# A change to a kernel

A Trainium2 kernel in raw Bass. Each change is traced through the code before it is run; then its result is given, and at the end why.

## The inputs

From the reference program:

~~~python
D_MODEL = 2048
BATCH = 1
SEQ = 256
DEPTH = 1
BRANCH_WIDTH = 1024
N_BRANCH = 3
GLA_HEADS = 4
GLA_DK = 128
GLA_DV = 256
GLA_RANK = 16
GLA_TAU = 16.0
GLA_CHUNK = 64
SWA_Q_HEADS = 16
SWA_KV_HEADS = 2
SWA_HEAD_DIM = 64
SWA_WINDOW = 128
MOBA_HEADS = 8
MOBA_HEAD_DIM = 128
MOBA_BLOCK = 256
MOBA_TOPK = 3
MOBA_Q_CHUNK = 16
DEEPNORM_ALPHA = (2 * DEPTH) ** 0.25
DEEPNORM_BETA = (8 * DEPTH) ** -0.25
LN_EPS = 1e-5
RMS_EPS = 1e-6
IN_SPLITS = (
    GLA_HEADS * GLA_DK, GLA_HEADS * GLA_DK, GLA_HEADS * GLA_DV, GLA_RANK, BRANCH_WIDTH,
    SWA_Q_HEADS * SWA_HEAD_DIM, SWA_KV_HEADS * SWA_HEAD_DIM, SWA_KV_HEADS * SWA_HEAD_DIM, BRANCH_WIDTH,
    MOBA_HEADS * MOBA_HEAD_DIM, MOBA_HEADS * MOBA_HEAD_DIM, MOBA_HEADS * MOBA_HEAD_DIM, BRANCH_WIDTH,
    N_BRANCH * D_MODEL,
)
VALUE_SEGMENTS = (2, 7, 11)
D_IN = sum(IN_SPLITS)
_first_inputs = first_inputs
_narrow_inputs = first_inputs
MIX_WIDTH = D_MODEL
CONV_CH = MIX_WIDTH // 2
CONV_GROUPS = 8
CHUNK = 64
def setup_inputs(seed=0):
    out = dict(first_inputs(seed))
    for name, value in second_inputs(seed + 1).items():
        if name != "x":
            out[name + "_2"] = value
    for name, value in third_inputs(seed + 2).items():
        if name != "x":
            out[name + "_3"] = value
    return out
def setup_inputs(seed=0):
    import zlib
    import numpy as np
    out = dict(_drawn_inputs(seed))
    spreads = {}
    factors = {'swa_sinks': 3.647, 'b_i_3': 6.288}
    for name, (base, spread) in spreads.items():
        noise = np.random.default_rng([zlib.crc32(name.encode()), seed]).standard_normal(out[name].shape)
        drawn = base * np.exp(spread * noise) if base else spread * noise
        out[name] = __import__('jax').numpy.asarray(drawn.astype(out[name].dtype))
    for name, factor in factors.items():
        out[name] = (out[name] * factor).astype(out[name].dtype)
    return out
~~~

## The kernel

This version passes the check below. Parts that the changes do not touch are left out, as marked.

~~~python
import math
from contextlib import ExitStack, contextmanager
import concourse.bass as bass
from concourse import mybir
import numpy as np
F32 = mybir.dt.float32
F32R = mybir.dt.float32r
I32 = mybir.dt.int32
ALU = mybir.AluOpType
ACT = mybir.ActivationFunctionType
AX = mybir.AxisListType.X
ds = bass.ds
P = 128
S = 256
D = 2048
KT = D // P
CH = 2
TW = 512
RING = 4
AHEAD = RING - 1
# ... lines 21 to 35 left out
CONV_W, SHORT_W, GD_H = 31, 4, 8
# ... lines 37 to 58 left out
R_CM = R_GLAG + 1
T_GDNW = 2
R_ALL = 64
# ... lines 62 to 67 stand in the diff
    BA, BA_OUT, GATES, CUM = 0, 8, 10, 14
    SHORT, BUILD, INVERSE, VALUES, OUT, CONV = 48, (92, 108), (118, 130), (124, 138), 142, 150
    def head(h):
        return Slots.BUILD[h // 4] + 2 * (h % 4)
class Count:
    def __init__(self):
        self.n, self.i, self.per = {}, None, {}
    def now(self, sem, k=0):
        v = self.n.get(sem, 0)
        self.n[sem] = v + k
        return v if self.i is None else v + self.i * self.per[sem]
    def next(self, sem, k=1):
        self.now(sem, k)
        return self.now(sem)
# ... lines 82 to 91 left out
class Section:
    def __init__(self, n, chunks, first, tiles, u0):
        self.n, self.chunks, self.first, self.tiles, self.u0 = n, chunks, first, tuple(tiles), u0
    def more(self, it):
        return it * (2 * self.chunks // RING)
    def chunk(self, u, c):
        return self.first + (u ^ self.u0) * self.chunks + c
# ... lines 99 to 101 left out
def plan_weights():
    first = [("aqk", 2), ("av", 2), ("bq", 2), ("bkv", 1), ("cqk", 4), ("cv", 2), ("ag", 2), ("bg", 2),
# ... lines 104 to 109 left out
    tiles, plan, widths, landed, u0 = [0, 0], {}, [], [], 0
    for name, n in order:
        chunks = {"down2": D_FF2 // P // CH, "down3": D_FF3 // P // CH}.get(name, KT // CH)
        plan[name] = Section(n, chunks, len(widths), tiles, u0)
        total = n * (chunks + BW // P // CH) if name == "merge" else n * chunks
        for c in range(total):
            widths.append(WIDTHS.get(name, TW))
            before = landed[-RING] if len(landed) >= RING else 0
# ... lines 118 to 125 left out
def tiles_of(eng, sec, unroll=False, opens=False, closes=False):
    n, a, b = sec.n, sec.u0, 1 - sec.u0
    pairs = n // 2 - closes
    alone = pairs if unroll else min(1, pairs) if opens else 0
    if pairs - alone == 1:
        alone = pairs
    for i in range(alone):
        yield 2 * i, a, i
        yield 2 * i + 1, b, i
    if alone < pairs:
        with eng.Fori(alone, pairs) as i:
            yield 2 * i, a, i
            yield 2 * i + 1, b, i
    if closes:
        yield 2 * pairs, a, pairs
        yield 2 * pairs + 1, b, pairs
    if n % 2:
        yield n - 1, a, pairs
def build(nc, I, out):
    plan, widths, landed = plan_weights()
    ctx = ExitStack()
    with ctx:
# ... lines 148 to 156 left out
        w_hi = sb("w_hi", [P, RING, CH, TW], F32R)
        w_lo = sb("w_lo", [P, RING, CH, TW], F32R)
        xT_at = free[0]
        x_both = sb("x_both", [P, KT, 2, S], F32R)
        x_hi, x_lo = x_both[:, :, 0], x_both[:, :, 1]
        xT = sb("xT", [P, 2 * KT, S], at=xT_at)
        xtok_at = free[0]
        xtok = sb("xtok", [P, 2, D])
        xtok_r = sb("xtok_r", [P, 2, D], F32R, xtok_at)
        ln_at = free[0]
        ln_gb = sb("ln_gb", [P, 2, D])
# ... lines 168 to 193 left out
        ps = ctx.enter_context(nc.psum_tensor("ps", [P, 8, 512], F32))
# ... lines 195 to 205 left out
        eps_ln, eps_rms, one, eps_diff = cols(0, 1), cols(1, 1), cols(2, 1), cols(3, 1)
# ... lines 207 to 211 left out
        stat = cols(72, 64)
        nmax, rsum, rinv, esink = ([cols(at + k, 4) for at in (136, 432)] for k in (0, 4, 8, 12))
        tokc = cols(160, 128)
# ... lines 215 to 218 left out
        w_used = [sem(f"w_used{s}") for s in range(RING)]
# ... lines 220 to 225 left out
        par_landed, ln_landed = sem("par_landed"), sem("ln_landed")
        out_written = sem("out_written")
        iotas, ident_ready = sem("iotas"), sem("ident_ready")
        dve_order, act_order = sem("dve_order"), sem("act_order")
        table_ready, tableT_ready, table_zeroed = sem("table_ready"), sem("tableT_ready"), sem("table_zeroed")
        xTp_ready, xTp_used = sem("xTp_ready"), sem("xTp_used")
        x_cols = sem("x_cols")
        half_done = sem("half_done")
        var_ready, std_ready, rstd_ready = sem("var_ready"), sem("std_ready"), sem("rstd_ready")
# ... lines 235 to 393 left out
        def _(sp):
# ... lines 395 to 397 left out
            def load(g, more, pieces):
                if g >= RING:
                    sp.wait_ge(lo_ready[g % RING], g // RING + more)
# ... lines 401 to 415 left out
            def parameters(c):
                if c == RING:
                    sp.wait_ge(table_zeroed, 1)
                if c < RING:
                    return
                for dst, src in params[5 * (c - RING):5 * (c - RING) + 5]:
                    sp.dma_start(dst, src).then_inc(par_landed, 16)
# ... lines 423 to 437 left out
            for j in range(4):
                for b in range(3):
                    gate_at, branch_at = C_MG + b * D + j * TW, j * TW
                    for c in range(MERGE):
                        g, more = sec.first + b * MERGE + c, j * (3 * MERGE // RING)
# ... lines 443 to 446 left out
                        if b == 0 and c == 2:
                            sp.wait_ge(tile_free[sec.u0], sec.tiles[sec.u0] + 3 * j)
# ... lines 449 to 451 left out
            tile_loads("wo", I["w_o"], 0)
            w = I["w_in_2"]
            sp.dma_start(ba_w, w[:, C_BA2:C_BA2 + 16].rearrange("(k p) c -> p k c", p=P)).then_inc(ba_landed, 16)
# ... lines 455 to 458 left out
            tile_loads("wout2", I["w_out_2"], 0, order=MIXED2)
            tile_loads("gu", I["w_gate_up_2"], 0, second=D_FF2)
            tile_loads("down2", I["w_down_2"], 0)
# ... lines 462 to 471 left out
            tile_loads("va", w, C_VA, 384)
            tile_loads("om", w, C_OM, 384)
# ... lines 474 to 484 stand in the diff
        posy = area(2048 + 3 * P, P)
        @block.gpsimd
# ... lines 487 to 494 left out
        def _(pe):
            n = Count()
            def products(out, left, right, start, stop):
                first = pe.matmul(out, left[0], right[0], start=start, stop=False)
                pe.matmul(out, left[0], right[1], start=False, stop=False)
# ... lines 500 to 506 stand in the diff
                    if opens is not None:
                        normed, base = opens
                        if not normed and c in (2, 4):
                            transpose_x(range(c + 2, c + 4), normed)
                        pe.wait_ge(xTp_used, base + c + 1)
                    chunk(g + c, more)
                    x = src(c, s)
                    if kind == "wide":
                        for k in range(CH):
                            for e in range(width // P):
                                first = pe.matmul(ps[:, at + e, :], w_hi[:, s, k, e * P:(e + 1) * P],
                                                  x_both[:, c * CH + k].rearrange("p h s -> p (h s)"), start=(c == 0 and k == 0), stop=False)
                                if k == 0 and e == 0:
                                    first.then_inc(w_used[(g + c - 1) % RING], 1)
                        if turning:
                            transpose_x(range(c + 1, c + 3), True)
                        for k in range(CH):
                            for e in range(width // P):
                                last = pe.matmul(ps[:, at + e, 0:S], w_lo[:, s, k, e * P:(e + 1) * P], x_hi[:, c * CH + k, :],
                                                 start=False, stop=(c == chunks - 1 and k == CH - 1))
# ... lines 527 to 545 stand in the diff
                        for e in range(width // P if kind == "F" else 2):
                            go, end = c == 0 and k == 0, c == chunks - 1 and k == CH - 1
                            if kind == "F":
                                out, go = ps[:, 2 * u + e // 2, (e % 2) * S:(e % 2) * S + S], go and e % 2 == 0
                                end = end and (e % 2 == 1 or e == width // P - 1)
                                wv = [v[:, s, k, e * P:(e + 1) * P] for v in (w_hi, w_lo)]
                                first, last = products(out, wv, [v[:, k, :] for v in x], go, end)
                            else:
                                out = ps[:, 2 * u + e, 0:width]
                                wv = [v[:, s, k, 0:width] for v in (w_hi, w_lo)]
                                first, last = products(out, [v[:, k, e * P:(e + 1) * P] for v in x], wv, go, end)
                            if k == 0 and e == 0 and g + c > 0:
                                first.then_inc(w_used[(g + c - 1) % RING], 1)
                        if c == chunks - 1 and k == CH - 1:
                            last.then_inc(tile_done[u], 1)
                        if side is not None and (halves or k == CH - 1):
# ... lines 562 to 573 stand in the diff
            def project_opening(name, normed=True, side=None, kind="F"):
                sec, base = plan[name], n.now(xTp_used)
                if normed:
                    pe.wait_ge(tile_free[sec.u0], sec.tiles[sec.u0])
                    keep_clock(sec.u0, 8)
                    transpose_x(range(2), normed)
                    keep_clock(sec.u0, 2)
                else:
                    transpose_x(range(4), normed)
                for t, u, it in tiles_of(pe, sec, side is not None, opens=True):
                    first = isinstance(t, int) and t == 0
# ... lines 585 to 587 left out
            def in_parts(parts):
                n.now(y_part, 4)
                def src(c, s):
                    pe.wait_ge(y_part, parts[c])
                    at = MIXED2[c] * CH
                    return [v[:, at:at + CH, :] for v in (y_hi, y_lo)]
                return src
            def project_pieces(name, ops, side=None):
# ... lines 596 to 600 left out
                for c in range(sec.chunks):
                    g = sec.first + c
                    chunk(g, 0)
                    for k in range(CH):
                        x = [v[:, c * CH + k, :] for v in (x_hi, x_lo)]
                        banks = set()
                        for kind, col, m, bank, at in ops:
                            w = [v[:, g % RING, k, col:col + m] for v in (w_hi, w_lo)]
                            for e in range(1 if kind == "F" else 2):
                                go = c == 0 and k == 0 and bank not in banks
                                end = c == sec.chunks - 1 and k == CH - 1 and (kind, col, e) == closes[bank]
                                if kind == "F":
                                    first, last = products(ps[0:m, bank, at:at + S], w, x, go, end)
                                else:
                                    first, last = products(ps[:, bank, at + e * m:at + e * m + m],
                                                           [v[:, e * P:(e + 1) * P] for v in x], w, go, end)
                                if not banks and k == 0 and g > 0:
                                    first.then_inc(w_used[(g - 1) % RING], 1)
                                banks.add(bank)
                    if c == sec.chunks - 1:
                        last.then_inc(tile_done[u], 1)
                    if side is not None and c % 2:
# ... lines 623 to 630 stand in the diff
                    for k in range(2):
                        for t in range(2):
                            last = pe.transpose(ps[:, 4 + g % 4, k * S + t * P:k * S + (t + 1) * P].bitcast(F32R),
                                                xtok_r[:, t, (2 * g + k) * P:(2 * g + k + 1) * P], ident_r[:])
                    last.then_inc(xTp_ready, 1)
            def attention_steps(seq):
                at = {k: n.now(k) for k in (logits_used, o_used, probs_ready, probsT_out)}
# ... lines 638 to 688 left out
            def inputs_of(A):
                if A.kind == "swa":
                    pe.wait_ge(root_ready, n.next(root_ready, 2))
# ... lines 692 to 769 left out
            def spread_scales(k, src, heads, at):
                pe.wait_ge(sq3_ready, k + 1)
                pe.wait_ge(o_used, n.now(o_used))
# ... lines 773 to 786 left out
            def first_mixers():
# ... lines 788 to 840 left out
                pe.wait_ge(sq_ready, n.next(sq_ready))
# ... lines 842 to 1018 left out
            hidden = lambda c, s: (h_hi[:, s], h_lo[:, s])
# ... lines 1020 to 1022 left out
            pe.wait_ge(xTp_used, n.now(xTp_used))
# ... lines 1024 to 1051 left out
            for j in range(4):
                for b in range(3):
                    it, g, more = 3 * j + b, sec.first + b * MERGE, j * (3 * MERGE // RING)
                    pe.wait_ge(tile_free[gate], sec.tiles[gate] + it)
                    tile("T", gate, g, more, sec.chunks, stationary(x_hi, x_lo), TW)
# ... lines 1057 to 1060 left out
                    tile("T", branch, g + sec.chunks, more, MERGE - sec.chunks, stationary(y1_hi, y1_lo, 8 * b), TW)
            def merged(c, s):
                if c == 2 and n.now(m_turned, 1) == 0:
# ... lines 1064 to 1079 stand in the diff
            project("vm", "T", width=384, side=side)
            project("qkc", "F", side=side)
            project("vc", "T", side=side)
            project("qka", "F", side=side)
            project("va", "T", width=384, side=side)
            project("om", "F", width=384, side=side)
            def mixed(c, s):
# ... lines 1087 to 1096 stand in the diff
            def link(ins):
                ins.then_inc(act_order, 1)
                act.wait_ge(act_order, n.next(act_order))
            for c in range(4):
                act.dma_start(xtok[:, :, c * TW:(c + 1) * TW], I["x"].rearrange("(t p) c -> p t c", p=P)[:, :, c * TW:(c + 1) * TW])\
                   .then_inc(x_landed[c], 16)
            def split(g, more=0, rows=None):
                s, width = g % RING, TW
                if isinstance(more, int):
                    g, more = g + more * RING, 0
                    if g >= len(widths):
                        return
                    width = widths[g]
                act.wait_ge(w_landed[s], landed[g] + more * 16)
                if g >= RING:
                    act.wait_ge(w_used[s], g // RING + more)
                last = act.activation(w_hi[:, s, :, 0:width], ring[:, s, :, 0:width], ACT.Copy)
# ... lines 1114 to 1132 stand in the diff
                def before(c):
                    if t is None:
                        if 0 < c < 3:
                            take_x(range(2 * c + 2, 2 * c + 4))
                    elif c in (0, 1):
                        take_x(range(2 * c, 2 * c + 2))
                    elif c in (3, 5):
# ... lines 1140 to 1143 left out
            def prime_hidden(name):
                for c in range(AHEAD):
                    s = (plan[name].first + c) % RING
                    act.activation(h_hi[:, s], hid[:, c * CH:(c + 1) * CH, :], ACT.Copy).then_inc(h_primed_hi, 1)
            def take_x(groups):
                for g in groups:
                    act.wait_ge(xTp_ready, n.next(xTp_ready))
                    act.activation(x_hi[:, 2 * g:2 * g + 2, :], ps[:, 4 + g % 4, :].rearrange("p (a s) -> p a s", a=2), ACT.Copy)\
                       .then_inc(xh_ready, 1)
            def load_ln(g, b):
                act.dma_start(ln_gb[:, 0, :], g.to_broadcast([P, D])).then_inc(ln_landed, 16)
                act.dma_start(ln_gb[:, 1, :], b.to_broadcast([P, D])).then_inc(ln_landed, 16)
# ... lines 1156 to 1164 left out
            def exp_steps(seq):
# ... lines 1166 to 1170 left out
                for s in range(4 * len(seq) + (8 if late else 6)):
                    g, u = (s - 2) // 4, (s - 2) % 4
                    if u < 2 and 0 <= g < len(seq):
# ... lines 1174 to 1178 left out
                        for t, (c0, c1) in enumerate(((0, P), (P, 384))):
# ... lines 1180 to 1184 left out
                            sums = {} if A.kind == "mlstm" else {"accum_out": rsum[e][:, k:k + 1]}
                            last = act.activation(A.p[:, u, c0:c1], A.sm[:, u, c0:c1], ACT.Exp,
                                                  bias=nmax[e][:, k:k + 1], **sums)
# ... lines 1188 to 1197 left out
            def third_mixers():
# ... lines 1199 to 1204 left out
                act.activation(t_ef, t_ef, ACT.Ln, bias=one).then_inc(log_ready, 1)
# ... lines 1206 to 1216 left out
                act.wait_ge(o_used, n.next(o_used, len(first_pairs) + mls.pairs))
# ... lines 1218 to 1259 left out
            def first_mixers():
# ... lines 1261 to 1264 left out
                act.activation(a_e[:, 0], a_e[:, 0], ACT.Ln, bias=one).then_inc(gla_act, 1)
# ... lines 1266 to 1294 left out
            def roots(dst, heads, scale, eps):
                for g in range(heads // 2):
                    act.wait_ge(ss_ready, n.next(ss_ready))
# ... lines 1298 to 1306 stand in the diff
                    take_x(range(2 * g, 2 * g + 2))
            def at_start(t):
                taken = opening(None)
                def before(c):
                    if t == 0:
                        taken(c)
                    elif c == 6:
# ... lines 1314 to 1339 left out
            for j in range(4):
                for b in range(3):
                    g, more = sec.first + b * MERGE + AHEAD, j * (3 * MERGE // RING)
                    for c in range(sec.chunks):
                        if c + AHEAD == sec.chunks - 1:
                            new = g - AHEAD + sec.chunks
                            act.wait_ge(lo_ready[new % RING], new // RING + more)
# ... lines 1347 to 1354 left out
                    for c in range(sec.chunks, MERGE):
                        split(g + c, more)
            def before_wo(c):
                if c == 2:
                    take_merged(3)
                if c == 4:
                    act.wait_ge(stage_over, 1)
# ... lines 1362 to 1369 stand in the diff
                sec = plan[name]
                for t, u, it in tiles_of(act, sec, opens=True, closes=True):
                    if isinstance(t, int) and t == sec.n - 2:
                        act.wait_ge(tile_free[1 - sec.u0], sec.tiles[1 - sec.u0] + 2)
                        prime_hidden("down2")
                    splits(sec, u, it, before=opening(t))
# ... lines 1376 to 1395 left out
            def second_mixers():
                for at in range(1000):
                    if at == 12:
# ... lines 1399 to 1401 left out
                        act.activation(t_e, t_e, ACT.Ln, bias=one).then_inc(gate_act, 1)
# ... lines 1403 to 1408 left out
                    for f in range(2):
                        if at == (90, 106)[f]:
                            act.wait_ge(sums2_ready, 3 + f)
                            act.activation(t_ln[:, f].rearrange("p w t c -> p (w t c)"), ps[:, 7, 16 * f:16 * f + 16], ACT.Ln,
                                           bias=eps_rms).then_inc(ln2_ready, 1)
# ... lines 1414 to 1442 left out
            def output_step(at):
# ... lines 1444 to 1454 left out
                if at == 9:
                    for half in range(2):
                        act.wait_ge(vn_mm, 5 + half)
                        r = d_osq[:, 4 * half:4 * half + 4].rearrange("p a s -> p (a s)")
                        act.activation(r, flat(4 + 2 * half), ACT.Ln, bias=eps_rms, scale=1.0 / (P * P)).then_inc(os_act, 1)
# ... lines 1460 to 1504 left out
            sec = plan["wout2"]
            def norm_rows(c):
                if c == 6:
                    act.wait_ge(stage_over, 2)
# ... lines 1509 to 1523 stand in the diff
                act.wait_ge(kif_landed, 32)
                act.activation(kif_hi[:], kif_w, ACT.Copy).then_inc(kif_hi_ready, 1)
            side = third_mixers()
            for t, u, it in tiles_of(act, plan["qkm"], True):
                splits(plan["qkm"], u, it, before=opening(t, third_rows), side=side if t else None)
            pass_by("qi", "vm", "qkc", "vc", "qka", "va", unroll=True, side=side)
            sec = plan["om"]
            for t, u, it in tiles_of(act, sec, True):
                splits(sec, u, it, side=side)
                act.wait_ge(tile_done[u], sec.taken(t)[1])
                act.activation(e_gate[:, 3 * t:3 * t + 3, :].rearrange("p a s -> p (a s)"),
                               ps[:, 2 * u:2 * u + 2, :].rearrange("p a s -> p (a s)")[:, 0:3 * S],
                               ACT.Sigmoid).then_inc(tile_free[u], 1)
# ... lines 1537 to 1544 stand in the diff
                    act.wait_ge(hid_ready, 2)
                    prime_hidden("down3")
                splits(sec, u, it, before=opening(t))
# ... lines 1548 to 1552 left out
                act.wait_ge(relu_done, t + 1)
                act.activation(hid[:, ds(4 * t, 4), :].rearrange("p a s -> p (a s)"), v, ACT.Square)\
                   .then_inc(hid_ready, 1)
# ... lines 1556 to 1563 stand in the diff
            def link(ins):
                ins.then_inc(dve_order, 1)
                dve.wait_ge(dve_order, n.next(dve_order))
# ... lines 1567 to 1570 left out
            def stt(o, a, s, b, op0, op1, **kw):
                return dve.scalar_tensor_tensor(o, a, s, b, op0, op1, **kw)
# ... lines 1573 to 1613 left out
            def split(g, more=0, rows=None):
                s, width = g % RING, TW
                if isinstance(more, int):
                    g, more = g + more * RING, 0
                    if g >= len(widths):
                        return
                    width = widths[g]
                dve.wait_ge(hi_ready[s], g // RING + 1 + more)
                last = tt(w_lo[:, s, :, 0:width], ring[:, s, :, 0:width], w_hi[:, s, :, 0:width].bitcast(F32), ALU.subtract)
                if rows is not None:
                    last = tt(h_lo[:, s], hid[:, rows:rows + CH, :], h_hi[:, s].bitcast(F32), ALU.subtract)
                last.then_inc(lo_ready[s], 1)
            def splits(sec, u, it, hidden=False, before=None, side=None, every=1, halves=False, final=False):
                for c in range(AHEAD, AHEAD + sec.chunks):
                    if before is not None:
# ... lines 1629 to 1635 stand in the diff
            def pass_by(*names, side=None, every=1):
                for name in names:
                    for t, u, it in tiles_of(dve, plan[name]):
                        splits(plan[name], u, it, side=side, every=every)
            def opening(t, name):
                def before(c):
# ... lines 1642 to 1651 left out
            def prime_hidden(name, times):
                for c in range(AHEAD):
                    s = (plan[name].first + c) % RING
                    dve.wait_ge(h_primed_hi, AHEAD * times + c + 1)
                    tt(h_lo[:, s], hid[:, c * CH:(c + 1) * CH, :], h_hi[:, s].bitcast(F32), ALU.subtract)\
                        .then_inc(h_primed, 1)
            def take_x(groups):
                for g in groups:
                    dve.wait_ge(xh_ready, n.next(xh_ready))
                    lo, hi = (v[:, 2 * g:2 * g + 2, :] for v in (x_lo, x_hi))
                    tt(lo, ps[:, 4 + g % 4, :].rearrange("p (a s) -> p a s", a=2), hi.bitcast(F32), ALU.subtract).then_inc(xTp_used, 1)
            def split_y(y, a, b):
                link(dve.tensor_copy(y_hi[:, a:b], y[:, a:b]))
                tt(y_lo[:, a:b], y[:, a:b], y_hi[:, a:b].bitcast(F32), ALU.subtract).then_inc(y_part, 1)
                dve.wait_ge(y_part, n.next(y_part))
# ... lines 1667 to 1685 left out
            def attention_steps(seq, scale, mask, y):
# ... lines 1687 to 1700 left out
                def lowered(g, u):
# ... lines 1702 to 1708 left out
                    else:
# ... lines 1710 to 1721 left out
                        stt(sm, ps[:, 4 + u, 0:384], scale(A), added, ALU.mult, ALU.add).then_inc(logits_used, 1)
# ... lines 1723 to 1732 left out
                def weights(g, u):
# ... lines 1734 to 1736 left out
                    if A.kind == "diff":
# ... lines 1738 to 1743 left out
                        stt(p0[:, P:384], p1[:, P:384], r[:, 3:4], p0[:, P:384], ALU.mult, ALU.add).then_inc(probs_ready, 1)
# ... lines 1745 to 1770 left out
                    if u < 2 and 0 <= g < len(seq) and (u == 1 or seq[g][0].outs == 2):
                        weights(g, u)
                    yield
# ... lines 1774 to 1797 stand in the diff
                    if t < sec.n - 1:
                        dve.wait_ge(tile_done[u], sec.tiles[u] + it + 1)
                        stt(xv, xv, ALPHA, ps[:, 2 * u:2 * u + 2, :], ALU.mult, ALU.add).then_inc(tile_free[u], 1)
                        dve.wait_ge(tile_free[u], sec.tiles[u] + it + 1)
                        dve.bn_stats(stat[:, 32 + 6 * t:38 + 6 * t], xv[:, 0])
                        dve.bn_stats(tokc[:, 6 * t:6 * t + 6], xv[:, 1])
# ... lines 1804 to 1824 stand in the diff
                for k in range(SHORT_W):
                    last = dve.tensor_copy(mcw[:, k, :].rearrange("p (a t) -> p a t", a=2),
                                           colp[:, 0:6, R_CM + 2 * k:R_CM + 2 * k + 2].rearrange("p t a -> p a t"))
# ... lines 1828 to 1847 left out
                stt(t_ef, t_lf, -1.0, t_lf, ALU.mult, ALU.min).then_inc(pre_ready, 1)
# ... lines 1849 to 1851 left out
                dve.tensor_reduce(lam[:, 0:2], lam_prod, AX, ALU.add).then_inc(lam_sum, 1)
# ... lines 1853 to 1902 left out
                dve.reciprocal(t_root[:, 0:12], t_root[:, 0:12]).then_inc(scale_ready, 1)
# ... lines 1904 to 1961 left out
            def lo_part3(k, a, b):
                dve.wait_ge(y3_hi, k)
                tt(y_lo[:, a:b], y3[:, a:b], y_hi[:, a:b].bitcast(F32), ALU.subtract).then_inc(y_part, 1)
            def first_mixers():
                yield
                dve.wait_ge(gla_mm, 1)
                for h in range(G_H):
                    tsc(a_b[:, h], ps[:, 4 + h // 2, (h % 2) * S:(h % 2 + 1) * S], colp[:, h, R_GLAB:R_GLAB + 1], ALU.add)\
                        .then_inc(dve_order, 1)
                dve.wait_ge(dve_order, n.next(dve_order, G_H))
                yield
                stt(a_e[:, 0], a_b, -1.0, a_b, ALU.mult, ALU.min).then_inc(gla_vec, 1)
# ... lines 1974 to 1992 left out
                def level_factors(lv):
                    half = 1 << lv
                    before, after = sides(a_b, lv)
# ... lines 1996 to 1998 left out
                    tt(right, after, mid, ALU.subtract).then_inc(gla_vec, 1)
# ... lines 2000 to 2053 left out
                dve.wait_ge(root_ready, n.next(root_ready, 2))
# ... lines 2055 to 2079 left out
            def at_start(t):
                def before(c):
# ... lines 2082 to 2156 left out
            def before_wo(c):
# ... lines 2158 to 2165 left out
            def hidden_up(name):
                sec = plan[name]
                for t, u, it in tiles_of(dve, sec, opens=True, closes=True):
# ... lines 2169 to 2171 left out
                    halves = whole(u ^ sec.u0, t + 1)
                    if u == sec.u0:
                        halves.then_inc(tile_free[u], 1)
                    else:
                        halves.then_inc(up_whole, 1)
# ... lines 2177 to 2179 left out
            def second_mixers():
                wide = wide_conv()
# ... lines 2182 to 2219 left out
            def wide_conv():
                for f in range(2):
                    for p in range(2):
                        before = n.now(wide_order, 2 * CONV_W)
                        for k in range(CONV_W):
                            for e in range(2):
# ... lines 2226 to 2229 left out
                                else:
                                    dve.wait_ge(wide_order, before + 2 * (k - 1) + e + 1)
# ... lines 2232 to 2234 left out
                        dve.wait_ge(wide_order, before + 2 * CONV_W)
            def narrow_step(at):
                if at == 0:
                    dve.wait_ge(ba_hi_ready, 1)
                    tt(ba_lo[:], ba_w, ba_hi[:].bitcast(F32), ALU.subtract).then_inc(ba_ready, 1)
# ... lines 2240 to 2242 left out
                if at == Slots.GATES:
# ... lines 2244 to 2246 left out
                    stt(t_e, t_ba, -1.0, t_ba, ALU.mult, ALU.min).then_inc(gate_pre, 1)
                if at == Slots.CUM:
# ... lines 2249 to 2251 left out
                    stt(t_g, t_x, -1.0, t_A.unsqueeze(1).to_broadcast([P, 2, 8]), ALU.mult, ALU.mult).then_inc(g_ready, 1)
# ... lines 2253 to 2268 left out
            def head_gates(f):
# ... lines 2270 to 2276 left out
                stt(t_gl[:, :, r], t_ln[:, f, 1], -0.5, t_lb[:, :, r], ALU.mult, ALU.add).then_inc(keys_ready, 1)
                dve.wait_ge(keys_ready, f + 1)
            def decays(h):
# ... lines 2280 to 2283 left out
                stt(dt[:, :, S:384], x[:, :, P:S], t_gk[:, 1, h:h + 1], causalT[:, S:384].unsqueeze(1).to_broadcast([P, 2, P]),
                    ALU.subtract, ALU.add).then_inc(dt_ready, 1)
# ... lines 2286 to 2331 left out
            def output_step(at):
# ... lines 2333 to 2335 left out
                if at == 2:
                    dve.wait_ge(vn_mm, 2)
                    dve.wait_ge(vb_ready, 2)
                    tt(d_vb[:, 1], d_vb[:, 1], flat(6), ALU.subtract).then_inc(vb_cut, 1)
# ... lines 2340 to 2347 left out
                if at == 10:
                    dve.wait_ge(os_act, 4)
                    stt(rows(8, 12), rows(8, 12), t_gw, root(0), ALU.mult, ALU.mult).then_inc(y2_done, 1)
# ... lines 2351 to 2362 left out
            def low_part(a, b, count):
                dve.wait_ge(y2_hi, count)
                tt(y_lo[:, a:b], y2[:, a:b], y_hi[:, a:b].bitcast(F32), ALU.subtract).then_inc(y_part, 1)
            def conv_norm_step(at):
                if at == 3:
                    dve.wait_ge(norm_mm, 1)
                    stt(c_acc, ps[:, 4:5, 0:S].to_broadcast([P, 8, S]), -1.0 / 1024, c_acc, ALU.mult, ALU.add).then_inc(norm_vec, 1)
# ... lines 2370 to 2416 left out
            for t, u, it in tiles_of(dve, sec, True):
                splits(sec, u, it, side=side)
# ... lines 2419 to 2422 left out
            layer_norm("wout3")
            for t, u, it in tiles_of(dve, plan["up3"], opens=True, closes=True):
                if isinstance(t, int) and t == plan["up3"].n - 2:
# ... lines 2426 to 2434 stand in the diff
    "gdn_dt_bias_2", "gdn_norm_w_2", "w_out_2", "ln1_g_2", "ln1_b_2", "w_gate_up_2", "w_down_2", "ln2_g_2",
    "ln2_b_2", "w_in_3", "conv_m_3", "b_i_3", "b_f_3", "m_norm_g_3", "lam_q1_3", "lam_k1_3", "lam_q2_3", "lam_k2_3",
# ... lines 2437 to 2457 left out
~~~

## The check

Each version is built for the chip and then run in the instruction-level simulator with its race detector on. The run must end, and the outputs must be finite and agree with the reference within bounds. A version can fail by a data race, a semaphore race, a deadlock, NaN or inf, wrong values, a read of memory that it has not written, or a refusal by the build. The simulator fills memory that was never written with NaN and refuses most reads of bytes that still belong to an earlier tile. The race detector takes semaphore waits and drains, with what follows from them, as order. Queue order serves between TensorE's matmuls and transposes, except in the row-tile case below; on another engine it does not order a compute instruction's write after an earlier compute instruction's read, whatever the distance. It also counts as data races, when nothing orders them, two engines on one PSUM bank and 32-partition quadrant, reads included; two matmuls from different row tiles of one tiling mode into one bank and quadrant; and two Pool instructions in which different Q7 cores both read or both write the same 16 partitions, the cores being counted from each operand's start partition. A wait on an engine's compute instruction covers its earlier compute instructions. Most reads of SBUF or PSUM bytes last written under another tensor's name are refused, padding included.

## Change 1, to the kernel above

~~~diff
--- before.py
+++ after.py
@@ -62,6 +62,7 @@
 MERGE = KT // CH + BW // P // CH
 WIDTHS = {"bkv": 2 * P, "va": 384, "vm": 384, "om": 384}
 W_KIF = 64 + 8 + 12
+LATE, LAST = 3, 4
 MIXED = (0, 1, 2, 6, 7, 3, 4, 5)
 MIXED2 = (4, 5, 0, 1, 2, 3, 6, 7)
 class Slots:
@@ -474,11 +475,12 @@
             tile_loads("wout3", I["w_out_3"], 0, order=MIXED)
             tile_loads("up3", I["w_up_3"], 0)
             tile_loads("down3", I["w_down_3"], 0)
-            for c in range(4):
-                sp.wait_ge(x_cols, 4 * 5 + c + 2)
-                sp.dma_start(out.rearrange("(t p) c -> p t c", p=P)[:, :, c * TW:(c + 1) * TW],
-                             xtok[:, :, c * TW:(c + 1) * TW]).then_inc(out_written, 16)
-            sp.wait_ge(out_written, 4 * 16)
+            for e in range(2):
+                for c in range(4):
+                    sp.wait_ge(x_cols, 4 * 10 + 4 * e + c + 1)
+                    sp.dma_start(out[e * P:(e + 1) * P, c * TW:(c + 1) * TW], xtok[:, e, c * TW:(c + 1) * TW])\
+                      .then_inc(out_written, 16)
+            sp.wait_ge(out_written, 8 * 16)
         posi = area(2048, P)
         posj = area(2048 + P, P)
         posx = area(2048 + 2 * P, P)
@@ -500,7 +502,7 @@
                 return first, pe.matmul(out, left[1], right[0], start=False, stop=stop)
             def chunk(g, more):
                 pe.wait_ge(lo_ready[g % RING], g // RING + 1 + more)
-            def tile(kind, u, g, more, chunks, src, width, opens=None, side=None, halves=False, at=0, normed_next=False):
+            def tile(kind, u, g, more, chunks, src, width, opens=None, side=None, halves=False, at=0, normed_next=0):
                 for c in range(chunks):
                     s = (g + c) % RING
                     turning = opens is not None and opens[0] and c in (1, 3, 5)
@@ -527,19 +529,21 @@
                         if c == chunks - 1:
                             last.then_inc(tile_done[u], 1)
                         continue
-                    if normed_next and c == chunks - 1:
+                    if c == chunks - normed_next:
+                        first_half = [(c, s, x)]
+                        for b in range(c + 1, chunks):
+                            chunk(g + b, more)
+                            first_half.append((b, (g + b) % RING, src(b, (g + b) % RING)))
                         for e in range(2):
-                            for k in range(CH):
-                                wv = [v[:, s, k, 0:width] for v in (w_hi, w_lo)]
-                                first, end = products(ps[:, 2 * u + e, 0:width], [v[:, k, e * P:(e + 1) * P] for v in x], wv,
-                                                      False, k == CH - 1)
-                                if k == 0 and e == 0:
-                                    first.then_inc(w_used[(g + c - 1) % RING], 1)
+                            for b, s, x in first_half:
+                                for k in range(CH):
+                                    wv = [v[:, s, k, 0:width] for v in (w_hi, w_lo)]
+                                    first, end = products(ps[:, 2 * u + e, 0:width], [v[:, k, e * P:(e + 1) * P] for v in x], wv,
+                                                          False, b == chunks - 1 and k == CH - 1)
+                                    if k == 0 and (b > c) == e:
+                                        first.then_inc(w_used[(g + b - 1) % RING], 1)
                             end.then_inc((half_done, tile_done[u])[e], 1)
-                        if side is not None:
-                            next(side)
-                            next(side)
-                        continue
+                        return
                     for k in range(CH):
                         if turning and k == 1:
                             transpose_x(range(c + 1, c + 3), True)
@@ -562,12 +566,12 @@
                             next(side)
             def stationary(hi, lo, at=0):
                 return lambda c, s: [v[:, at + c * CH:at + (c + 1) * CH, :] for v in (hi, lo)]
-            def project(name, kind, src=stationary(x_hi, x_lo), width=TW, side=None, unroll=False, halves=False, norm=False):
+            def project(name, kind, src=stationary(x_hi, x_lo), width=TW, side=None, unroll=False, halves=False, norm=0):
                 sec = plan[name]
-                for t, u, it in tiles_of(pe, sec, unroll or norm or side is not None):
+                for t, u, it in tiles_of(pe, sec, unroll or norm > 0 or side is not None):
                     pe.wait_ge(tile_free[u], sec.tiles[u] + it)
                     tile(kind, u, sec.chunk(u, 0), sec.more(it), sec.chunks, src, width, side=side, halves=halves,
-                         normed_next=norm and t == sec.n - 1)
+                         normed_next=norm if t == sec.n - 1 else 0)
             def keep_clock(u, times):
                 for i in range(times):
                     pe.matmul(ps[:, 2 * u, 0:S], ident, upper[:, 0:S], start=True, stop=True)
@@ -623,8 +627,12 @@
                         next(side)
             def transpose_x(groups, normed):
                 for g in groups:
-                    if normed and (g % 2 == 0 or g == 1):
-                        pe.wait_ge(x_cols, n.next(x_cols))
+                    if normed and g < 2:
+                        pe.wait_ge(x_cols, n.now(x_cols) + 3 + g)
+                    elif normed and g % 2 == 0:
+                        pe.wait_ge(x_cols, n.now(x_cols) + 4 + g)
+                        if g == 6:
+                            n.now(x_cols, 10)
                     elif g % 2 == 0 and not normed:
                         pe.wait_ge(x_landed[g // 2], 16)
                     pe.wait_ge(xTp_used, max(0, n.now(xTp_used, 1) - 3))
@@ -1064,16 +1072,16 @@
                     turn_merged(3)
                 pe.wait_ge(m_split, c // 2 + 1)
                 return stationary(m_hi, m_lo)(c, s)
-            project("wo", "T", merged, norm=True)
+            project("wo", "T", merged, norm=LATE)
             project_opening("cvg0")
             side = second_mixers()
             project("cvg1", "F", side=side, halves=True)
             project("qkv", "F", side=side, halves=True)
             project("z", "F", side=side, halves=True)
-            project("wout2", "T", in_parts((1, 1, 2, 2, 3, 3, 4, 4)), side=side, halves=True, norm=True)
+            project("wout2", "T", in_parts((1, 1, 2, 2, 3, 3, 4, 4)), side=side, halves=True, norm=LATE)
             project_opening("gu", kind="wide")
             pe.wait_ge(h_primed, AHEAD)
-            project("down2", "T", hidden, norm=True)
+            project("down2", "T", hidden, norm=LATE)
             side = third_mixers()
             project_opening("qkm", side=side)
             project("qi", "F", side=side)
@@ -1087,10 +1095,10 @@
                 pe.wait_ge(y_part, n.now(y_part) + (2, 3, 5, 5, 5, 5, 6, 6)[c])
                 at = MIXED[c] * CH
                 return [v[:, at:at + CH, :] for v in (y_hi, y_lo)]
-            project("wout3", "T", mixed, norm=True)
+            project("wout3", "T", mixed, norm=LATE)
             project_opening("up3", kind="wide")
             pe.wait_ge(h_primed, 2 * AHEAD)
-            project("down3", "T", hidden, norm=True)
+            project("down3", "T", hidden, norm=LAST)
         @block.scalar
         def _(act):
             n = Count()
@@ -1114,19 +1122,22 @@
                 if rows is not None:
                     last = act.activation(h_hi[:, s], hid[:, rows:rows + CH, :], ACT.Copy)
                 last.then_inc(hi_ready[s], 1)
-            def splits(sec, u, it, hidden=False, before=None, side=None, every=1, halves=False, final=False):
+            def splits(sec, u, it, hidden=False, before=None, side=None, every=1, halves=False, final=False, normed=False):
                 for c in range(AHEAD, AHEAD + sec.chunks):
                     if before is not None:
                         before(c - AHEAD)
+                    if normed and c == AHEAD + sec.chunks - 2:
+                        ln_root(0)
                     split(sec.chunk(u, c), sec.more(it), c % sec.chunks * CH if hidden and not (final and c >= sec.chunks) else None)
                     if side is not None and (c - AHEAD) % every == every - 1:
                         next(side)
                         if halves:
                             next(side)
-            def pass_by(*names, hidden=False, unroll=False, side=None, every=1):
+            def pass_by(*names, hidden=False, unroll=False, side=None, every=1, norm=False):
                 for name in names:
                     for t, u, it in tiles_of(act, plan[name], unroll):
-                        splits(plan[name], u, it, hidden, side=side, every=every, final=hidden and t == plan[name].n - 1)
+                        last = norm and t == plan[name].n - 1
+                        splits(plan[name], u, it, hidden, side=side, every=every, final=hidden and last, normed=last)
             def root_table():
                 act.activation(stat[:, 62:63], one, ACT.Sqrt)
             def opening(t, then=None):
@@ -1298,9 +1309,9 @@
                     last = act.activation(dst[:, 2 * g:2 * g + 2, :].rearrange("p a s -> p (a s)"), ps[:, 4 + g % 4, :],
                                           ACT.Sqrt, bias=eps, scale=scale)
                     last.then_inc(root_ready, 1)
-            def ln_roots():
+            def ln_root(e):
                 act.wait_ge(var_ready, n.next(var_ready))
-                act.activation(stat[:, 28:30], stat[:, 26:28], ACT.Sqrt, bias=eps_ln).then_inc(std_ready, 1)
+                act.activation(stat[:, 28 + e:29 + e], stat[:, 3 + 2 * e:4 + 2 * e], ACT.Sqrt, bias=eps_ln).then_inc(std_ready, 1)
             for g in range(AHEAD):
                 split(g)
                 if g < 2:
@@ -1362,8 +1373,8 @@
                     load_ln(I["ln_g"], I["ln_b"])
                     root_table()
             for t, u, it in tiles_of(act, plan["wo"], True):
-                splits(plan["wo"], u, it, before=before_wo if t == 0 else None)
-            ln_roots()
+                splits(plan["wo"], u, it, before=before_wo if t == 0 else None, normed=t == plan["wo"].n - 1)
+            ln_root(1)
             def cross_half(u):
                 act.activation(f_sg[:, u], ps[:, 4 * u:4 * u + 4, S:2 * S], ACT.Copy).then_inc(cross_out, 1)
             def hidden_gate(name):
@@ -1509,15 +1520,15 @@
                     load_ln(I["ln1_g_2"], I["ln1_b_2"])
                     root_table()
             for t, u, it in tiles_of(act, sec, True):
-                splits(sec, u, it, before=norm_rows if t == 0 else None, side=side, halves=True)
-            ln_roots()
+                splits(sec, u, it, before=norm_rows if t == 0 else None, side=side, halves=True, normed=t == sec.n - 1)
+            ln_root(1)
             hidden_gate("gu")
             u, count = plan["gu"].taken(plan["gu"].n - 1)
             act.wait_ge(tile_free[u], count)
             load_ln(I["ln2_g_2"], I["ln2_b_2"])
             root_table()
-            pass_by("down2", hidden=True, unroll=True)
-            ln_roots()
+            pass_by("down2", hidden=True, unroll=True, norm=True)
+            ln_root(1)
             def third_rows():
                 for r, name in enumerate(("lam_q1_3", "lam_k1_3", "lam_q2_3", "lam_k2_3")):
                     act.dma_start(lam_rows[:, r], I[name].to_broadcast([P, 64])).then_inc(lam_landed, 16)
@@ -1537,8 +1548,8 @@
             hi_part3(3, 9, 12)
             load_ln(I["ln1_g_3"], I["ln1_b_3"])
             root_table()
-            pass_by("wout3", unroll=True)
-            ln_roots()
+            pass_by("wout3", unroll=True, norm=True)
+            ln_root(1)
             sec = plan["up3"]
             for t, u, it in tiles_of(act, sec, opens=True, closes=True):
                 if isinstance(t, int) and t == sec.n - 2:
@@ -1556,8 +1567,8 @@
             act.wait_ge(hid_ready, sec.n)
             load_ln(I["ln2_g_3"], I["ln2_b_3"])
             root_table()
-            pass_by("down3", hidden=True, unroll=True)
-            ln_roots()
+            pass_by("down3", hidden=True, unroll=True, norm=True)
+            ln_root(1)
         @block.vector
         def _(dve):
             n = Count()
@@ -1629,7 +1640,7 @@
                         before(c - AHEAD)
                     if side is not None and (c - AHEAD) % every == every - 1:
                         next(side)
-                    if not final or c < AHEAD + sec.chunks - 1:
+                    if not final or c < AHEAD + sec.chunks - 2:
                         split(sec.chunk(u, c), sec.more(it), c % sec.chunks * CH if hidden and not (final and c >= sec.chunks) else None)
                     if halves and side is not None:
                         next(side)
@@ -1774,24 +1785,35 @@
             def inverse_roots(dst, heads):
                 dve.wait_ge(root_ready, n.next(root_ready, heads // 2))
                 link(dve.reciprocal(dst, dst))
-            def centred(c):
-                for t in range(2):
-                    xv = xtok[:, t, c * TW:(c + 1) * TW]
-                    last = stt(xv, xv, stat[:, 2 + 2 * t:3 + 2 * t], ln_gb[:, 0, c * TW:(c + 1) * TW], ALU.subtract, ALU.mult)
-                last.then_inc(dve_order, 1)
-            def scaled(c, parts=1):
-                dve.wait_ge(dve_order, n.next(dve_order))
+            def centred(c, e):
+                xv = xtok[:, e, c * TW:(c + 1) * TW]
+                stt(xv, xv, stat[:, 2 + 2 * e:3 + 2 * e], ln_gb[:, 0, c * TW:(c + 1) * TW], ALU.subtract, ALU.mult)\
+                    .then_inc(dve_order, 1)
+            def scaled(c, e, parts=1):
                 wide = TW // parts
                 for a in range(c * TW, (c + 1) * TW, wide):
-                    for t in range(2):
-                        xv = xtok[:, t, a:a + wide]
-                        last = stt(xv, xv, stat[:, 28 + t:29 + t], ln_gb[:, 1, a:a + wide], ALU.mult, ALU.add)
-                    last.then_inc(x_cols, 1)
-            def normed_cols(c):
-                centred(c)
-                scaled(c)
-            def layer_norm(name, hidden=False, before=None, side=None):
+                    xv = xtok[:, e, a:a + wide]
+                    stt(xv, xv, stat[:, 28 + e:29 + e], ln_gb[:, 1, a:a + wide], ALU.mult, ALU.add).then_inc(x_cols, 1)
+            def normed_cols(c, halves=(0, 1)):
+                for e in halves:
+                    centred(c, e)
+                dve.wait_ge(dve_order, n.next(dve_order, len(halves)))
+                for e in halves:
+                    scaled(c, e)
+            def norm_half(e, sums, parts):
+                at = stat[:, 2 + 2 * e:4 + 2 * e]
+                dve.bn_aggr(at, sums).then_inc(var_ready, 1)
+                dve.wait_ge(var_ready, n.next(var_ready))
+                if e == 0:
+                    dve.wait_ge(ln_landed, n.next(ln_landed, 32))
+                centred(0, e)
+                dve.wait_ge(std_ready, n.next(std_ready))
+                dve.reciprocal(stat[:, 28 + e:29 + e], stat[:, 28 + e:29 + e]).then_inc(dve_order, 1)
+                dve.wait_ge(dve_order, n.next(dve_order, 2))
+                scaled(0, e, parts)
+            def layer_norm(name, hidden=False, before=None, side=None, ends=False):
                 sec = plan[name]
+                parts = 1 if ends else 2
                 for t, u, it in tiles_of(dve, sec, True):
                     splits(sec, u, it, hidden, before=before if t == 0 else None, side=side, halves=True, final=t == sec.n - 1)
                     xv = xtok[:, :, t * TW:(t + 1) * TW]
@@ -1804,21 +1826,18 @@
                         continue
                     dve.wait_ge(half_done, n.next(half_done))
                     link(stt(xv[:, 0], xv[:, 0], ALPHA, ps[:, 2 * u, :], ALU.mult, ALU.add))
-                    dve.bn_stats(stat[:, 32 + 6 * t:38 + 6 * t], xv[:, 0])
+                    link(dve.bn_stats(stat[:, 32 + 6 * t:38 + 6 * t], xv[:, 0]))
+                    norm_half(0, stat[:, 32:56], parts)
+                    if ends:
+                        for c in range(1, 4):
+                            normed_cols(c, (0,))
+                    else:
+                        split(sec.chunk(u, AHEAD + sec.chunks - 2), sec.more(it))
                     dve.wait_ge(tile_done[u], sec.tiles[u] + it + 1)
                     stt(xv[:, 1], xv[:, 1], ALPHA, ps[:, 2 * u + 1, :], ALU.mult, ALU.add).then_inc(tile_free[u], 1)
                     dve.wait_ge(tile_free[u], sec.tiles[u] + it + 1)
-                    last = dve.bn_stats(tokc[:, 6 * t:6 * t + 6], xv[:, 1])
-                link(last)
-                dve.bn_aggr(stat[:, 2:4], stat[:, 32:56])
-                link(dve.bn_aggr(stat[:, 4:6], tokc[:, 0:24]))
-                dve.tensor_copy(stat[:, 26:28], stat[:, 3:6:2]).then_inc(var_ready, 1)
-                dve.wait_ge(ln_landed, n.next(ln_landed, 32))
-                centred(0)
-                dve.wait_ge(std_ready, n.next(std_ready))
-                dve.reciprocal(stat[:, 28:30], stat[:, 28:30]).then_inc(rstd_ready, 1)
-                dve.wait_ge(rstd_ready, n.next(rstd_ready))
-                scaled(0, 2)
+                    link(dve.bn_stats(tokc[:, 6 * t:6 * t + 6], xv[:, 1]))
+                    norm_half(1, tokc[:, 0:24], parts)
             def third_mixers():
                 dve.wait_ge(kif_hi_ready, 1)
                 tt(kif_lo[:], kif_w, kif_hi[:].bitcast(F32), ALU.subtract).then_inc(kif_ready, 1)
@@ -2426,9 +2445,9 @@
                     prime_hidden("down3", 1)
                 splits(plan["up3"], u, it, before=opening(t, "up3"))
                 whole(u ^ plan["up3"].u0, plan["gu"].n + t + 1).then_inc(tile_free[u], 1)
-            layer_norm("down3", hidden=True)
+            layer_norm("down3", hidden=True, ends=True)
             for c in range(1, 4):
-                normed_cols(c)
+                normed_cols(c, (1,))
 _INS = [
     "x", "w_in", "gla_w_up", "gla_b", "gla_norm_g", "swa_sinks", "b_merge", "w_branch", "w_o", "ln_g", "ln_b", "w_in_2",
     "conv_dw_w_2", "conv_dw_b_2", "conv_ln_g_2", "conv_ln_b_2", "gdn_conv_w_2", "gdn_A_log_2",
~~~

### Trace

1. The hunks, in order.
 - Constants `LATE, LAST = 3, 4` are added.
 - SP stores the output by token half: eight DMAs, `x_cols` from 41 to 48, `out_written` 128.
 - PE `tile`: `normed_next` becomes a count, and the last chunks are run half by half on banks `2u` and `2u+1`, with `w_used`, `half_done` and `tile_done`.
 - PE `project` passes `norm` on. `transpose_x` has new `x_cols` waits.
 - PE call sites: wo, wout2, down2 and wout3 take `LATE`; down3 takes `LAST`.
 - ACT: `splits` calls `ln_root(0)` before its second-last chunk; `ln_root(e)` uses `stat` columns 3+2e and 28+e. All LN sites add `ln_root(1)`.
 - DVE: `splits` with `final` omits two chunks instead of one. `centred`, `scaled`, `normed_cols`, `norm_half` and `layer_norm` work per half, with `dve_order`, `var_ready`, `std_ready`, `ln_landed` and `x_cols`.
 - DVE tail: down3 with `ends=True`, then half 1 for columns 1 to 3.

2. Do the `x_cols` counts agree? An inner norm gives `scaled(0, 0, 2)` = 2, `scaled(0, 1, 2)` = 2, then three `normed_cols(c)` at 2 each: 10 in all. PE waits base+3 for group 0 (half 0 parts 1 and 2, half 1 part 1), base+4 for group 1, base+6, +8, +10 for groups 2, 4, 6, and then adds 10. Each value is the last increment of the columns that group reads. Four such norms make 40. In down3 `parts` is 1: half 0 gives 41 to 44, half 1 gives 45 to 48, and SP waits `4 * 10 + 4 * e + c + 1`. All agree; the DMA shapes are [128, 512] on both sides.

3. Is the per-half statistics chain ordered? `link(dve.bn_stats(...))` precedes `bn_aggr`, whose `var_ready` DVE waits on before `centred` reads the mean. ACT waits the same count and writes `stat` 28+e; DVE issues `centred`, waits `std_ready`, then issues the reciprocal; `centred` and the reciprocal give two `dve_order` increments, met by `n.next(dve_order, 2)`. `normed_cols` issues one or two `centred` and waits for `len(halves)`. The Trainium skill's Vector page says that the drain does not make a same-engine read-after-write safe, and here each such read has a semaphore. The next norm's ACT write of `stat` 28 follows a later `var_ready`, which covers the earlier DVE reads. `ln_landed` is taken once, at e = 0, for 32. Ordered.

4. Do the half-done banks collide? DVE reads bank `2u` only after `half_done`, raised on the last e = 0 product, while PE goes on in `2u+1`. The Trainium skill's PSUM page says different banks run clean. Half 1 waits `tile_done`. No conflict.

5. The ring under `LATE` = 3, wo's last tile, 8 chunks. At c = 5 PE calls `chunk(g + 6)` and `chunk(g + 7)` before any product of chunk 5. Chunk 7 lies in the slot of chunk 3. ACT's split of it waits `act.wait_ge(w_used[s], g // RING + more)`, hence the release of chunk 3. That release is on the first product of chunk 4 (`first.then_inc(w_used[(g + c - 1) % RING], 1)`), already issued. So PE proceeds. In the group, b = 5 at e = 0 releases 4; b = 6 and b = 7 at e = 1 release 5 and 6, after their last reads. Each chunk is released once.

6. Does ACT or DVE then stall with `LATE`? ACT splits 3 to 8, where 8 needs 4 released, then takes `ln_root(0)`, which needs `half_done`. PE's e = 0 needs only chunks 5 to 7. DVE splits 3 to 8, skips 9 and 10, normalises half 0, then calls `split(sec.chunk(u, AHEAD + sec.chunks - 2), ...)`, chunk 9. ACT's split of 9 needs 5 released, which comes in e = 1. No cycle. Chunk 10 was skipped before as well; its later split would stand in lines left out.

7. Do the lost side steps matter in wout2? The `return` drops `next(side)` on PE for chunks 5 to 7 of the last tile, six calls. The inputs of wout2, `in_parts((1, 1, 2, 2, 3, 3, 4, 4))`, are all needed by the end of tile 0, so the work that makes them comes before tile 3. The generator's tail is left out; nothing printed depends on it.

8. The ring under `LAST` = 4, down3's last tile. Let the tile have N chunks, with global index G for chunk N−4. On reaching c = N−4, PE runs `chunk(g + c, more)` for G, which is satisfiable: G was split after the release of G−4. Then `if c == chunks - normed_next:` holds, and the loop `for b in range(c + 1, chunks): chunk(g + b, more)` waits for G+1, G+2 and G+3. Not one product of G has been issued.

9. Can G+3 be ready? It has slot (G+3) % 4 = (G−1) % 4, the slot of chunk G−1. PE waits `lo_ready[(G+3) % 4]` at (G+3)//4 + 1. That increment is DVE's split of G+3, which waits `hi_ready` for it, which is ACT's split of G+3. ACT first waits `w_used[(G+3) % 4]` ≥ (G+3)//4. Chunks of that slot up to and including G−1 number exactly (G+3)//4, one increment each, so G−1 must have been released. For instance, G = 400: slot 3, chunks 3, 7, ..., 399 are 100 releases, and 403//4 = 100.

10. Who releases G−1? Chunk G−1 itself was run by the plain path; its first product increments `w_used[(g + c - 1) % RING]`, the slot of G−2. The release of G−1 is on the first product of G. In the new code that is `if k == 0 and (b > c) == e` with b = c and e = 0, below the wait loop. So PE waits for `lo_ready` of G+3, DVE for `hi_ready` of G+3, ACT for `w_used` of G−1, and that comes only from PE's blocked instruction. SP gives no way out: a landed ring slot does not replace the `w_used` wait, which stands for every g ≥ RING.

11. Could another increment stand in? The count is met exactly by one release per chunk, so a spare would have to exist in a line left out; none is printed in down3, and a spare would let ACT overwrite `w_hi` early everywhere. The wait also does not depend on D_FF3: with N = 4 the group merely starts at c = 0 and meets the same slot. `ln_root(0)` does not come into it, since ACT stops at an earlier split.

12. Weighing: statistics, `x_cols`, banks and the three-chunk groups close. The four-chunk group in down3 takes all four slots before releasing the one that its fourth chunk needs. The cycle is the same on every schedule and is forecast to stop the run in the last projection.

Verdict before the run: it deadlocks (chance of passing: 3 in 100).

### Result

The version deadlocked.

~~~text
DeadlockException: Deadlock detected!
simulate(): machine quiescent with 49 timeline(s) still parked — deadlock:
  core 0 I-19769: parked on SemWait { wait: SyncWait { sync_type: semaphore, id: 111, ant_name: Some("lo_ready3"), wait_mode: sem_ge_imm, wait_value: Some(284), wait_reg: None }, receive_overhead_ns: 29 }
  core 0 I-19
~~~

## Trying a fix

Steps 8 to 10 found it: `lo_ready3` at 284 is `chunk` of global 1135, the group's G+3, with G−1 = 1131 unreleased; the message is cut after it. Taking each later chunk's wait after the preceding products keeps `LAST = 4` and lets G's first product release 1131.

~~~diff
--- before.py
+++ after.py
@@ -532,9 +532,10 @@
                     if c == chunks - normed_next:
                         first_half = [(c, s, x)]
-                        for b in range(c + 1, chunks):
-                            chunk(g + b, more)
-                            first_half.append((b, (g + b) % RING, src(b, (g + b) % RING)))
                         for e in range(2):
-                            for b, s, x in first_half:
+                            for b in range(c, chunks):
+                                if e == 0 and b > c:
+                                    chunk(g + b, more)
+                                    first_half.append((b, (g + b) % RING, src(b, (g + b) % RING)))
+                                b, s, x = first_half[b - c]
                                 for k in range(CH):
                                     wv = [v[:, s, k, 0:width] for v in (w_hi, w_lo)]
~~~

G's first product at e = 0 now precedes the wait for G+3, so ACT and DVE can split it before `half_done` is needed. The e = 1 pass reuses the four recorded chunks, whose slots nothing refills, down3 being likely the last section. Release counts stay the same. The three-chunk groups only wait later. The remaining risk is a race or a wrong value in the final per-half norm and stores, which the deadlock may have hidden. Chance of passing: 88 in 100.

The patched version passed the check.

The pass bears out that waiting before the products closed the cycle, on the simulator; the patched version was not run on a chip. The patch cures the fault: the awaited release is now issued first. `LAST = 4`, the half order and the release places all stay. It gives up only the wait for a whole group up front. The printed loads and `project` calls end with `down3`, and the reuse at e = 1 does not need it to be last: each release still follows the last read of its chunk. The section sizes are left out, so that global 1135 is the last chunk of `down3` rests on left-out lines; the printed part of the message gives only the count and names no engine.

## Why change 1 failed

The deciding rule comes from the code: a chunk is released only by a product of the next chunk. With four slots, the fourth chunk of a group needs the release that the group's first product gives. Before the change each `chunk` wait stood directly above its own chunk's products, so the preceding chunk's products were already issued.

A chip would hang too (not run): the same waits are unsatisfiable, which the Trainium skill's debugging page lists as a cause of hangs.

The trace in hindsight. The forecast was right by the right cause. Steps 8 to 10 decided it.

Step 6 left the later split of chunk 10 to unprinted lines, step 7 left the generator's tail there, and step 11 left any spare increment there. The stall settles the last. The pass of the patched version, which keeps `LATE`, supports closing steps 2 to 4, 6 and 7 in the simulator. The patch also moves the early wait of step 5, so the support for that step is the failing run, which, if global 1135 lies in `down3`, got past the four `LATE` groups before it stopped.

To carry over. When a change waits for several ring chunks before computing on the first, count the group against the ring's slots and find which instruction releases the slot that the last chunk needs. Here three of four slots could be awaited at once, but the fourth needed a release issued only after the wait.
